# Hybrid transformer block with pooling, convolution, gated recurrence and squared-ReLU MLP

A Trainium2 kernel in Tile, and a series of changes to it. Each change is traced through the code, then its result is given.

The kernel handles the sequence in four chunks and walks a fixed list `items` of input (`W`), output (`O`), MLP up (`U`) and MLP down (`D`) products on TensorE, with every float32 operand split into a high and a low part. `Weights` streams weight blocks through raw tiles of tag `wr` and split tiles of tag `wh`, a fixed distance ahead of their use. The up product is a seven-product block scheme on halves of weights and activations, using weight sums that `gen_sums` stores in DRAM. Norms, convolutions, the recurrence, pooling and gating are Python generators mainly on VectorE and ScalarE, which `pump` and `need` interleave between the products. Tile orders all engines through the tiles they read and write, and each tag has a fixed number of slots.

## The inputs

The reference program's inputs, by name, type and shape:

~~~text
x: float32 [1, 2048, 1024]
meta_tokens: float32 [16, 1024]
mix_norm_g: float32 [1, 1024]
w_in: float32 [1, 1024, 1792]
pool_w: float32 [1, 4, 64, 64]
pool_scale: float32 [1, 256]
convb_dw_w: float32 [1, 31, 256]
convb_dw_b: float32 [1, 256]
convb_ln_g: float32 [1, 256]
convb_ln_b: float32 [1, 256]
convb_pw_w: float32 [1, 256, 256]
rg_conv_w: float32 [1, 4, 512]
rg_conv_b: float32 [1, 512]
rg_w_a: float32 [1, 8, 64, 64]
rg_b_a: float32 [1, 512]
rg_w_x: float32 [1, 8, 64, 64]
rg_b_x: float32 [1, 512]
rg_lambda: float32 [1, 512]
w_out: float32 [1, 1024, 1024]
mlp_norm_g: float32 [1, 1024]
w_up: float32 [1, 1024, 4096]
w_down: float32 [1, 4096, 1024]
final_norm_g: float32 [1024]
~~~

## The kernel

This version passes the check below.

~~~python
import numpy as np
import concourse.bass as bass
import concourse.bacc as bacc
import concourse.tile as tile
from concourse import mybir
from concourse.bass_utils import run_bass_kernel_spmd
F32 = mybir.dt.float32
F32R = mybir.dt.float32r
AF = mybir.ActivationFunctionType
ALU = mybir.AluOpType
P = 128
D = 1024
KB = D // P
NT = 512
NCH = 4
META = 16
W0 = NT + META
FG = 4
EPS = 1e-6
CONVK = 31
HLB = 1
TB = 5
HB = 14
NU = D * 4 // (2 * P)
WR = 4
WH = 5
FR = 4
LA_SPLIT = WH
LA_DMA = WH + WR
SBF = 3
PAT0 = (0,1,2,2)
PAT1 = (0,1,2)
BUD0 = 5000
BUD_U = 150
BUD_D = 3000
GELU_C = 0.7978845608028654
_VECS = [
    ("g1", 8), ("g2", 8), ("gf", 8), ("psc", 2), ("lam", 4), ("ba", 4), ("bx", 4),
    ("rcb", 4), ("cb", 2), ("lng", 2), ("lnb", 2), ("rcw", 16), ("cw", 62),
]
_VOFF = {}
_o = 0
for _n, _c in _VECS:
    _VOFF[_n] = (_o, _c)
    _o += _c
NVEC = _o
_WORDER = (
    [("bv", 0, 2), ("bg", 0, 4), ("bv", 1, 3), ("bg", 1, 5)]
    + [("cx", i, 10 + i) for i in range(4)]
    + [("ua", i, i) for i in range(2)]
    + [("z", i, 6 + i) for i in range(4)]
)
def build(nc, tc, x0, xr, w_in, w_out, w_fold, w_up, w_down, vecs, gates, pools, pws, out):
    V = nc.vector
    A = nc.scalar
    T = nc.tensor
    from contextlib import ExitStack
    es = ExitStack()
    sb = es.enter_context(tc.tile_pool(name="sb", bufs=1))
    pm = es.enter_context(tc.tile_pool(name="pm", bufs=5, space=bass.MemoryType.PSUM))
    pb = es.enter_context(tc.tile_pool(name="pb", bufs=3, space=bass.MemoryType.PSUM))
    dp = es.enter_context(tc.tile_pool(name="dp", bufs=1, space=bass.MemoryType.DRAM))
    uid = [0]
    def nm(s):
        uid[0] += 1
        return f"{s}_{uid[0]}"
    def t_(tag, cols, bufs, dt=F32):
        shape = [P] + (list(cols) if isinstance(cols, (list, tuple)) else [cols])
        return sb.tile(shape, dt, name=nm(tag), tag=tag, bufs=bufs)
    def ps_main():
        return pm.tile([P, NT], F32, name=nm("pm"), tag="pm")
    def ps_back():
        return pb.tile([P, NT], F32, name=nm("pb"), tag="pb")
    def split(hi, lo, src):
        A.activation(out=hi, in_=src, func=AF.Copy)
        V.tensor_tensor(out=lo, in0=src, in1=hi.bitcast(F32), op=ALU.subtract)
    vec = t_("vec", NVEC, 1)
    nc.sync.dma_start(out=vec, in_=vecs)
    def vc(name, i=0):
        o, _ = _VOFF[name]
        return vec[:, o + i : o + i + 1]
    def vr(name):
        o, n = _VOFF[name]
        return vec[:, o : o + n]
    ones = t_("ones", P, 1, F32R)
    V.memset(ones.bitcast(F32), 1.0)
    eps = t_("eps", 1, 1)
    V.memset(eps, EPS)
    invw = []
    for b, (w0, w1) in enumerate(((2, 4), (8, 16))):
        invw.append((1.0 / w0, 1.0 / w1))
    cst = {}
    wo_fold = dp.tile([KB, P, 512], F32, name="wo_fold", tag="wo_fold")
    sums = [dp.tile([P, 2048], F32, name=f"sums_{u}", tag=f"sums_{u}") for u in range(NU)]
    def w_raw(src, tag="xr", bufs=2):
        n = src.shape[-1]
        t = t_(tag, 512, bufs)[:, :n]
        nc.sync.dma_start(out=t, in_=src)
        return t
    def split_to(hi, lo, raw, scale=None):
        if scale is None:
            split(hi, lo, raw)
        else:
            A.activation(out=hi, in_=raw, func=AF.Copy, scale=scale)
            V.scalar_tensor_tensor(out=lo, in0=raw, scalar=scale, in1=hi.bitcast(F32), op0=ALU.mult, op1=ALU.subtract)
    def f_tile(raw, scale=None):
        t = t_("hl", (2, W0), HLB, F32R)[:, :, :512]
        split_to(t[:, 0], t[:, 1], raw, scale)
        return t
    def gen_fold():
        pl, pw = b_tile(), b_tile()
        r1, r2 = w_raw(pools), w_raw(pws)
        split(pl[:, 0, :256], pl[:, 1, :256], r1)
        split(pw[:, 0, :512], pw[:, 1, :512], r2)
        yield 1300
        def store(ps, k, nh):
            t = t_("s", W0, SBF)[:, :NT]
            A.activation(out=t, in_=ps, func=AF.Copy)
            nc.sync.dma_start(
                out=wo_fold[nh * 4 : nh * 4 + 4, :, k * P : (k + 1) * P].rearrange("j p c -> p j c"),
                in_=t.rearrange("p (j c) -> p j c", j=4),
            )
        for nh in range(2):
            for b in range(2):
                w = f_tile(w_raw(w_fold[b][:, nh * 512 : nh * 512 + 512]), vc("psc", b))
                ps = ps_back()
                mm3(ps, [(pl[:, 0, b * P : (b + 1) * P], pl[:, 1, b * P : (b + 1) * P], w[:, 0], w[:, 1])])
                store(ps, b, nh)
                yield 750
            pss = [ps_back() for _ in range(2)]
            for j in range(2):
                w = f_tile(w_raw(w_fold[2 + j][:, nh * 512 : nh * 512 + 512]))
                for i in range(2):
                    m0 = j * 256 + i * P
                    mm3(pss[i], [(pw[:, 0, m0 : m0 + P], pw[:, 1, m0 : m0 + P], w[:, 0], w[:, 1])], j == 0, j == 1)
                yield 700
            for i in range(2):
                store(pss[i], 2 + i, nh)
            yield 0
    def gen_sums(u):
        a11, a12, a21, a22 = (t_(t, W0, n)[:, :512] for t, n in (("s", SBF), ("t", TB), ("t", TB), ("s", SBF)))
        for t, m, c0 in ((a21, 1, 0), (a22, 1, 512), (a11, 0, 0), (a12, 0, 512)):
            nc.sync.dma_start(out=t, in_=w_up[2 * u + m][:, c0 : c0 + 512])
        yield 0
        V.tensor_tensor(out=a22, in0=a21, in1=a22, op=ALU.add)
        V.tensor_tensor(out=a21, in0=a11, in1=a21, op=ALU.subtract)
        nc.sync.dma_start(out=sums[u][:, 1536:2048], in_=a22)
        nc.sync.dma_start(out=sums[u][:, 1024:1536], in_=a21)
        yield 1400
        V.tensor_tensor(out=a11, in0=a22, in1=a11, op=ALU.subtract)
        V.tensor_tensor(out=a12, in0=a12, in1=a11, op=ALU.subtract)
        nc.sync.dma_start(out=sums[u][:, 0:512], in_=a11)
        nc.sync.dma_start(out=sums[u][:, 512:1024], in_=a12)
        yield 1400
    def load_consts():
        hl = t_("c_gw", (2, 1024), 1, F32R)
        for c0 in (0, 512):
            split(hl[:, 0, c0 : c0 + 512], hl[:, 1, c0 : c0 + 512], w_raw(gates[:, c0 : c0 + 512]))
        cst["gw"] = hl
        yield 1500
        lam = vr("lam")
        s = t_("sp", (8, 4), 1)
        al, e, den, w, w2, q, m = (s[:, i, :] for i in range(7))
        V.tensor_scalar(out=al, in0=lam, scalar1=-1.0, scalar2=None, op0=ALU.mult)
        V.tensor_scalar(out=m, in0=al, scalar1=0.0, scalar2=None, op0=ALU.max)
        V.tensor_tensor(out=al, in0=al, in1=lam, op=ALU.max)
        A.activation(out=e, in_=al, func=AF.Exp, scale=-1.0)
        V.tensor_scalar(out=den, in0=e, scalar1=2.0, scalar2=None, op0=ALU.add)
        V.reciprocal(den, den)
        V.tensor_tensor(out=w, in0=e, in1=den, op=ALU.mult)
        V.tensor_tensor(out=w2, in0=w, in1=w, op=ALU.mult)
        NTERM = 10
        V.tensor_scalar(out=q, in0=w2, scalar1=1.0 / (2 * NTERM + 1), scalar2=1.0 / (2 * NTERM - 1), op0=ALU.mult, op1=ALU.add)
        for i in range(NTERM - 2, -1, -1):
            V.tensor_tensor(out=q, in0=q, in1=w2, op=ALU.mult)
            V.tensor_scalar(out=q, in0=q, scalar1=1.0 / (2 * i + 1), scalar2=None, op0=ALU.add)
        V.tensor_tensor(out=q, in0=q, in1=w, op=ALU.mult)
        V.scalar_tensor_tensor(out=q, in0=q, scalar=2.0, in1=m, op0=ALU.mult, op1=ALU.add)
        csp = t_("csp", (2, 4), 1)
        V.tensor_scalar(out=csp[:, 0, :], in0=q, scalar1=-8.0, scalar2=None, op0=ALU.mult)
        V.tensor_scalar(out=csp[:, 1, :], in0=q, scalar1=4.0, scalar2=None, op0=ALU.mult)
        cst["csp"] = csp
        yield 2500
    tail_b = [t_(f"tlb{i}", 30, 1) for i in range(2)]
    tail_a = [t_(f"tla{i}", 16, 1) for i in range(2)]
    tail_x = [t_(f"tlx{i}", 3, 1) for i in range(4)]
    state = [t_(f"st{i}", 1, 1) for i in range(4)]
    class Weights:
        def __init__(self, srcs):
            self.srcs = srcs
            self.raw = {}
            self.hl = {}
            self.nd = 0
            self.ns = 0
        def dma(self, n):
            while self.nd < min(n, len(self.srcs)):
                self.raw[self.nd] = w_raw(self.srcs[self.nd](), "wr", WR)
                self.nd += 1
        def split(self, n):
            while self.ns < min(n, len(self.srcs)):
                self.dma(self.ns + 1)
                t = t_("wh", (2, 512), WH, F32R)
                split(t[:, 0], t[:, 1], self.raw.pop(self.ns))
                self.hl[self.ns] = t
                self.ns += 1
        def ahead(self, n):
            self.split(n + LA_SPLIT)
            self.dma(n + LA_DMA)
    PRODS = ((0, 0), (0, 1), (1, 0))
    def mm_tile(w, rhs, subs):
        pss = [ps_main() for _ in subs]
        for k in range(KB):
            for j, (a, b) in enumerate(PRODS):
                for ps, (s0, s1) in zip(pss, subs):
                    T.matmul(
                        ps[:, : s1 - s0], w[k // 4][:, a, (k % 4) * P : (k % 4 + 1) * P], rhs[k][:, b, s0:s1],
                        start=(k == 0 and j == 0), stop=(k == KB - 1 and j == 2),
                    )
        return pss
    def mm_block(ps, w, op):
        for k in range(4):
            for j, (a, b) in enumerate(PRODS):
                T.matmul(
                    ps, w[:, a, k * P : (k + 1) * P], op[k // 2][:, b, (k % 2) * 256 : (k % 2) * 256 + 256],
                    start=(k == 0 and j == 0), stop=(k == 3 and j == 2),
                )
    def mm3(ps, pairs, first=True, last=True):
        n = len(pairs)
        for q, (wh, wl, rh, rl) in enumerate(pairs):
            T.matmul(ps, wh, rh, start=(first and q == 0), stop=False)
            T.matmul(ps, wh, rl, start=False, stop=False)
            T.matmul(ps, wl, rh, start=False, stop=(last and q == n - 1))
    def split_new(src):
        n = src.shape[-1]
        hl = t_("hl", (2, W0), HLB, F32R)
        hi, lo = hl[:, 0, :n], hl[:, 1, :n]
        split(hi, lo, src)
        return hi, lo
    def colsum(src):
        n = src.shape[-1]
        hi, lo = split_new(src)
        ps = ps_back()
        T.matmul(ps[:, :n], ones, hi, start=True, stop=False)
        T.matmul(ps[:, :n], ones, lo, start=False, stop=True)
        return ps
    def rsqrt_of(pss, bounds, scale):
        rs = t_("rs", W0, 2)
        for ps, (c0, c1) in zip(pss, bounds):
            A.activation(out=rs[:, c0:c1], in_=ps[:, : c1 - c0], func=AF.Sqrt, bias=eps, scale=scale)
        c0, c1 = bounds[0][0], bounds[-1][1]
        V.reciprocal(rs[:, c0:c1], rs[:, c0:c1])
        return rs
    def add_square(ss, src, c0, c1, first):
        if first:
            A.activation(out=ss[:, c0:c1], in_=src, func=AF.Square)
        else:
            sq = t_("fr", W0, FR)
            A.activation(out=sq[:, c0:c1], in_=src, func=AF.Square)
            V.tensor_tensor(out=ss[:, c0:c1], in0=ss[:, c0:c1], in1=sq[:, c0:c1], op=ALU.add)
    class Chunk:
        pass
    ch = []
    for c in range(NCH):
        o = Chunk()
        o.c = c
        o.tw = W0 if c == 0 else NT
        o.off = META if c == 0 else 0
        o.ub, o.cx, o.z, o.ua = {}, {}, {}, {}
        o.y = {}
        o.done = set()
        o.held, o.tiles = [], {}
        ch.append(o)
    def subs_of(o, full=True):
        if o.c == 0:
            return [(0, 264), (264, 528)] if full else [(META, W0)]
        return [(0, NT)]
    def a_tile():
        return t_("U", (2, NT), 8, F32R)
    def b_tile():
        return t_("H", (2, W0), HB, F32R)
    def gen_x0(o):
        o.x = []
        tw = o.tw
        raws = []
        for k in range(KB):
            raw = t_("s", W0, SBF) if k < 3 else t_("t", W0, TB)
            nc.sync.dma_start(out=raw, in_=x0[k])
            raws.append(raw)
            if k == 0:
                wts.dma(2)
        for k in range(KB):
            hl = b_tile()
            if k == 0:
                wts.split(2)
            A.activation(out=hl[:, 0, :], in_=raws[k], func=AF.Copy, scale=vc("g1", k))
            V.scalar_tensor_tensor(out=hl[:, 1, :], in0=raws[k], scalar=vc("g1", k), in1=hl[:, 0, :].bitcast(F32), op0=ALU.mult, op1=ALU.subtract)
            o.x.append(hl)
        yield 0
        pss = [ps_back() for _ in subs_of(o)]
        for k in range(KB):
            sq = t_("fr", W0, FR)
            A.activation(out=sq, in_=raws[k], func=AF.Square)
            for ps, (s0, s1) in zip(pss, subs_of(o)):
                T.matmul(ps[:, : s1 - s0], ones.bitcast(F32), sq[:, s0:s1], start=(k == 0), stop=(k == KB - 1))
        o.rs1 = rsqrt_of(pss, subs_of(o), 1.0 / D)
        yield 0
    def gen_x(o):
        o.x = []
        if o.c > 1:
            ss = t_("ss", W0, 2)
        for k in range(KB):
            hl = a_tile()
            raw = t_("xr", NT, 2)
            nc.sync.dma_start(out=raw, in_=xr[o.c - 1, k])
            if o.c > 1:
                add_square(ss, raw, 0, NT, k == 0)
            split_to(hl[:, 0], hl[:, 1], raw, vc("g1", k))
            o.x.append(hl)
            yield 1300
        if o.c > 1:
            o.rs1 = rsqrt_of([colsum(ss[:, :NT])], subs_of(o), 1.0 / D)
            yield 3500
    def gen_late(o):
        ss = t_("ss", W0, 2)
        for k in range(KB):
            raw = t_("xr", NT, 2)
            nc.sync.dma_start(out=raw, in_=xr[o.c - 1, k])
            add_square(ss, raw, 0, NT, k == 0)
            yield 620
        o.rs1 = rsqrt_of([colsum(ss[:, :NT])], subs_of(o), 1.0 / D)
        yield 3500
        for kind, i, t in o.held:
            evac_w(o, kind, i, [t])
            yield 700
    def ptile(o, kind, i):
        if o.c == 0:
            return t_("H", 542, HB) if kind == "z" else t_("h", 542, 10)
        cols, bufs = {"bv": (542, 2), "cx": (531, 4), "z": (NT, 4), "ua": (W0, 2)}[kind]
        return t_("P" + kind, cols, bufs)
    def evac_w(o, kind, i, pss):
        c, tw = o.c, o.tw
        subs = subs_of(o, kind != "z")
        def scaled(dst, d0):
            base = subs[0][0]
            for ps, (s0, s1) in zip(pss, subs):
                V.tensor_tensor(out=dst[:, d0 + s0 - base : d0 + s1 - base], in0=ps[:, : s1 - s0], in1=o.rs1[:, s0:s1], op=ALU.mult)
        late = c == 1
        if late and pss[0] is not None and not hasattr(o, "rs1"):
            d0 = {"bv": 30, "cx": 3, "z": 0, "ua": META, "bg": 0}[kind]
            t = t_("h", 542, 10) if kind == "bg" else ptile(o, kind, i)
            A.activation(out=t[:, d0 : d0 + NT], in_=pss[0], func=AF.Copy)
            o.held.append((kind, i, t[:, d0 : d0 + NT]))
            o.tiles[kind, i] = t
            return
        def get():
            return o.tiles[kind, i] if late else ptile(o, kind, i)
        if kind == "bv":
            o.ub[i] = t = get()
            scaled(t, 30 - o.off)
        elif kind == "bg":
            t = o.ub[i]
            b0 = 30 - o.off
            g = o.tiles[kind, i] if late else t_("s", W0, SBF)
            scaled(g, 0)
            A.activation(out=g[:, :tw], in_=g[:, :tw], func=AF.Sigmoid)
            V.tensor_tensor(out=t[:, b0 : b0 + tw], in0=t[:, b0 : b0 + tw], in1=g[:, :tw], op=ALU.mult)
            if c == 0:
                V.memset(t[:, 0:b0], 0.0)
            else:
                V.tensor_copy(t[:, 0:30], tail_b[i])
            if c < NCH - 1:
                V.tensor_copy(tail_b[i], t[:, 512:542])
            o.done.add(("ub", i))
        elif kind == "cx":
            o.cx[i] = t = get()
            scaled(t, 3)
            if c == 0:
                V.memset(t[:, 0:3], 0.0)
            else:
                V.tensor_copy(t[:, 0:3], tail_x[i])
            if c < NCH - 1:
                V.tensor_copy(tail_x[i], t[:, tw : tw + 3])
            o.done.add(("cx", i))
        elif kind == "z":
            o.z[i] = t = get()
            scaled(t, 0)
            o.done.add(("z", i))
        else:
            o.ua[i] = t = get()
            scaled(t, META - o.off)
            if c > 0:
                V.tensor_copy(t[:, 0:META], tail_a[i])
            if c < NCH - 1:
                V.tensor_copy(tail_a[i], t[:, NT:W0])
            o.done.add(("ua", i))
    def gen_pool(o, b):
        u = o.ua[b]
        lo_half, up_half = slice(0, 64), slice(64, 128)
        s2 = t_("s", W0, SBF)
        V.tensor_tensor(out=s2[:, 1:W0], in0=u[:, 1:W0], in1=u[:, 0 : W0 - 1], op=ALU.add)
        yield 620
        s4 = t_("s", W0, SBF)
        if b == 0:
            V.tensor_tensor(out=s4[up_half, 3:W0], in0=s2[up_half, 3:W0], in1=s2[up_half, 1 : W0 - 2], op=ALU.add)
            yield 620
        else:
            V.tensor_tensor(out=s4[:, 3:W0], in0=s2[:, 3:W0], in1=s2[:, 1 : W0 - 2], op=ALU.add)
            yield 620
            V.tensor_tensor(out=s2[:, 7:W0], in0=s4[:, 7:W0], in1=s4[:, 3 : W0 - 4], op=ALU.add)
            yield 620
            V.tensor_tensor(out=s4[up_half, 15:W0], in0=s2[up_half, 15:W0], in1=s2[up_half, 7 : W0 - 8], op=ALU.add)
            yield 620
        V.scalar_tensor_tensor(out=u[lo_half, META:W0], in0=s2[lo_half, META:W0], scalar=invw[b][0], in1=u[lo_half, META:W0], op0=ALU.mult, op1=ALU.subtract)
        V.scalar_tensor_tensor(out=u[up_half, META:W0], in0=s4[up_half, META:W0], scalar=invw[b][1], in1=u[up_half, META:W0], op0=ALU.mult, op1=ALU.subtract)
        yield 1300
        o.y[b] = u[:, META:W0]
    def gen_taps(o, i):
        a = t_("ca", NT, 2)
        if not hasattr(o, "acc"):
            o.acc = {}
        o.acc[i] = a
        A.activation(out=a, in_=o.ub[i][:, 0:NT], func=AF.Identity, scale=vc("cw", i * CONVK), bias=vc("cb", i))
        yield 0
        for k in range(1, CONVK):
            V.scalar_tensor_tensor(out=a, in0=o.ub[i][:, k : k + NT], scalar=vc("cw", i * CONVK + k), in1=a, op0=ALU.mult, op1=ALU.add)
            yield 670
        o.done.add(("taps", i))
    def gen_ln(o):
        acc = [o.acc[0], o.acc[1]]
        sq = [o.ub[0], o.ub[1]]
        V.tensor_tensor(out=sq[0][:, :NT], in0=acc[0], in1=acc[1], op=ALU.add)
        ps = colsum(sq[0][:, :NT])
        yield 1250
        for i in range(2):
            V.scalar_tensor_tensor(out=acc[i], in0=ps, scalar=-1.0 / 256.0, in1=acc[i], op0=ALU.mult, op1=ALU.add)
            A.activation(out=sq[i][:, :NT], in_=acc[i], func=AF.Square)
        yield 1250
        V.tensor_tensor(out=sq[0][:, :NT], in0=sq[0][:, :NT], in1=sq[1][:, :NT], op=ALU.add)
        ps = colsum(sq[0][:, :NT])
        yield 1250
        rs = rsqrt_of([ps], [(0, NT)], 1.0 / 256.0)
        yield 3300
        for i in range(2):
            V.tensor_tensor(out=acc[i], in0=acc[i], in1=rs[:, :NT], op=ALU.mult)
            A.activation(out=acc[i], in_=acc[i], func=AF.Identity, scale=vc("lng", i), bias=vc("lnb", i))
            A.activation(out=sq[i][:, :NT], in_=acc[i], func=AF.Sigmoid)
            V.tensor_tensor(out=acc[i], in0=acc[i], in1=sq[i][:, :NT], op=ALU.mult)
            o.y[2 + i] = acc[i]
        yield 2500
    def gen_rg(o, i):
        c, tw = o.c, o.tw
        u = o.cx[i]
        R = slice(0, tw)
        xc = t_("t", W0, TB)
        A.activation(out=xc[:, R], in_=u[:, 0:tw], func=AF.Identity, scale=vc("rcw", i * 4), bias=vc("rcb", i))
        for k in range(1, 4):
            V.scalar_tensor_tensor(out=xc[:, R], in0=u[:, k : k + tw], scalar=vc("rcw", i * 4 + k), in1=xc[:, R], op0=ALU.mult, op1=ALU.add)
            yield 670
        hi, lo = split_new(xc[:, R])
        w = cst["gw"]
        r = t_("t", W0, TB)
        g = t_("t", W0, TB)
        for q, (dst, bias) in enumerate(((r, "ba"), (g, "bx"))):
            for s0, s1 in subs_of(o):
                ps = ps_back()
                o_ = q * 512 + i * P
                mm3(ps[:, : s1 - s0], [(w[:, 0, o_ : o_ + P], w[:, 1, o_ : o_ + P], hi[:, s0:s1], lo[:, s0:s1])])
                A.activation(out=dst[:, s0:s1], in_=ps[:, : s1 - s0], func=AF.Sigmoid, bias=vc(bias, i))
        yield 620
        csp = cst["csp"]
        a = t_("t", W0, TB)
        A.activation(out=a[:, R], in_=r[:, R], func=AF.Exp, scale=csp[:, 0, i : i + 1])
        s = r
        A.activation(out=s[:, R], in_=r[:, R], func=AF.Tanh, scale=csp[:, 1, i : i + 1])
        V.tensor_tensor(out=g[:, R], in0=g[:, R], in1=xc[:, R], op=ALU.mult)
        rt = xc
        A.activation(out=rt[:, R], in_=s[:, R], func=AF.Sqrt)
        yield 620
        V.scalar_tensor_tensor(out=s[:, R], in0=a[:, R], scalar=1.0, in1=s[:, R], op0=ALU.add, op1=ALU.mult)
        A.activation(out=s[:, R], in_=s[:, R], func=AF.Copy, scale=-1.0, bias=1.0)
        yield 660
        V.scalar_tensor_tensor(out=rt[:, R], in0=a[:, R], scalar=1.0, in1=rt[:, R], op0=ALU.add, op1=ALU.mult)
        yield 660
        V.tensor_tensor(out=rt[:, R], in0=rt[:, R], in1=g[:, R], op=ALU.mult)
        yield 620
        V.tensor_tensor_scan(out=u[:, R], data0=s[:, R], data1=rt[:, R], initial=(0.0 if c == 0 else state[i]), op0=ALU.mult, op1=ALU.add)
        if c < NCH - 1:
            V.tensor_copy(state[i], u[:, tw - 1 : tw])
        o.done.add(("rg", i))
        yield 700
    def gen_gelu(o, i):
        z = o.z[i]
        q = t_("s", W0, SBF)
        A.activation(out=q[:, :NT], in_=z[:, :NT], func=AF.Square)
        A.activation(out=q[:, :NT], in_=q[:, :NT], func=AF.Copy, scale=0.044715, bias=1.0)
        V.tensor_tensor(out=q[:, :NT], in0=q[:, :NT], in1=z[:, :NT], op=ALU.mult)
        A.activation(out=q[:, :NT], in_=q[:, :NT], func=AF.Tanh, scale=GELU_C)
        yield 620
        V.scalar_tensor_tensor(out=z[:, :NT], in0=q[:, :NT], scalar=1.0, in1=z[:, :NT], op0=ALU.add, op1=ALU.mult)
        o.done.add(("gelu", i))
        yield 660
    def gen_gate(o, i):
        z, hs = o.z[i], o.cx[i]
        V.scalar_tensor_tensor(out=z[:, :NT], in0=z[:, :NT], scalar=0.5, in1=hs[:, o.off : o.off + NT], op0=ALU.mult, op1=ALU.mult)
        o.y[4 + i] = z[:, :NT]
        yield 670
    class Lane:
        def __init__(self, todo):
            self.todo = todo
            self.cur = None
        def step(self, done):
            while True:
                if self.cur is None:
                    for n, (cond, make) in enumerate(self.todo):
                        if cond <= done:
                            self.cur = make()
                            self.todo.pop(n)
                            break
                    else:
                        return None
                try:
                    return next(self.cur)
                except StopIteration:
                    self.cur = None
        def empty(self):
            return self.cur is None and not self.todo
    class Mix:
        def __init__(self, o):
            self.o = o
            rest = []
            for i in range(4):
                rest.append(({("cx", i)}, lambda i=i: gen_rg(o, i)))
                if i % 2 == 1:
                    rest.append(({("ua", i // 2)}, lambda i=i: gen_pool(o, i // 2)))
            for i in range(4):
                rest.append(({("z", i)}, lambda i=i: gen_gelu(o, i)))
                rest.append(({("rg", i), ("gelu", i)}, lambda i=i: gen_gate(o, i)))
            self.lanes = [
                Lane([({("ub", 0)}, lambda: gen_taps(o, 0)), ({("taps", 0), ("taps", 1)}, lambda: gen_ln(o))]),
                Lane([({("ub", 1)}, lambda: gen_taps(o, 1))]),
                Lane(rest),
            ]
            if o.c == 1:
                self.lanes.append(Lane([(set(), lambda: gen_late(o))]))
            self.turn = 0
        def step(self):
            pat = PAT0 if self.o.c == 0 else PAT1
            want = pat[self.turn % len(pat)]
            if not self.lanes[-1].empty() and self.o.c == 1:
                want = len(self.lanes) - 1
            seen = -1
            while seen != len(self.o.done):
                seen = len(self.o.done)
                for n in [want] + [m for m in range(len(self.lanes)) if m != want]:
                    v = self.lanes[n].step(self.o.done)
                    if v is not None:
                        self.turn += 1
                        return v
            return None
        def empty(self):
            return all(l.empty() for l in self.lanes)
    def gen_ysplit(o, n=KB):
        o.u = {}
        while len(o.u) < KB:
            ready = [k for k in o.y if k not in o.u]
            if not ready:
                yield None
                continue
            k = ready[0]
            hl = b_tile()
            split(hl[:, 0, :NT], hl[:, 1, :NT], o.y[k])
            o.u[k] = hl
            yield 620
    def htile(o, j):
        if o.c == NCH - 1 and j >= 4:
            return t_("Pcx", 531, 4)
        if o.c == NCH - 1 and j >= 2:
            return t_("Pua", W0, 2)
        return t_("h", 542, 10)
    def evac_o(o, j, ps):
        if j == 0:
            o.h = []
            o.ss2 = t_("ss", W0, 2)
        raw = t_("xr", NT, 2)
        nc.sync.dma_start(out=raw, in_=(x0[j, :, META:W0] if o.c == 0 else xr[o.c - 1, j]))
        h = htile(o, j)
        V.tensor_tensor(out=h[:, :NT], in0=ps, in1=raw, op=ALU.add)
        add_square(o.ss2, h[:, :NT], 0, NT, j == 0)
        o.h.append(h)
    def gen_norm2(o):
        rs = rsqrt_of([colsum(o.ss2[:, :NT])], [(0, NT)], 1.0 / D)
        yield 3300
        o.u2 = ops = {n: [b_tile(), b_tile()] for n in ("B11", "T2", "T3", "T1", "B21", "T4", "B22")}
        free = [("s", SBF)] * SBF + [("t", TB)] * TB
        def norm(p, khalf, thalf):
            tag, n = free.pop()
            dst = t_(tag, W0, n)[:, :NT]
            c0 = thalf * 256
            for q in range(2):
                k = khalf * 4 + p * 2 + q
                V.scalar_tensor_tensor(
                    out=dst[:, q * 256 : q * 256 + 256], in0=o.h[k][:, c0 : c0 + 256], scalar=vc("g2", k),
                    in1=rs[:, c0 : c0 + 256], op0=ALU.mult, op1=ALU.mult,
                )
            return dst
        def sub(dst, x, y):
            V.tensor_tensor(out=dst, in0=x, in1=y, op=ALU.subtract)
        def put(n, p, raw):
            t = ops[n][p]
            split(t[:, 0, :NT], t[:, 1, :NT], raw)
        b11, b12, t1, b22, t2 = [], [], [], [], []
        for p in range(2):
            b11.append(norm(p, 0, 0))
            put("B11", p, b11[p])
            yield 1700
        for p in range(2):
            b12.append(norm(p, 0, 1))
            sub(b11[p], b12[p], b11[p])
            t1.append(b11[p])
            yield 1700
        for p in range(2):
            b22.append(norm(p, 1, 1))
            t2.append(t_(*(lambda g: (g[0], W0, g[1]))(free.pop()))[:, :NT])
            sub(t2[p], b22[p], t1[p])
            put("T2", p, t2[p])
            yield 2400
        for p in range(2):
            sub(b12[p], b22[p], b12[p])
            put("T3", p, b12[p])
            yield 1400
        free += [("s", SBF)] * SBF + [("t", TB)] * TB
        for p in range(2):
            put("T1", p, t1[p])
            yield 700
        for p in range(2):
            b21 = norm(p, 1, 0)
            put("B21", p, b21)
            sub(t2[p], b21, t2[p])
            put("T4", p, t2[p])
            yield 3000
        for p in range(2):
            put("B22", p, b22[p])
        yield 1400
    def up_unit(o, u, h0):
        fa, fb = a_tile(), a_tile()
        o.f += [fa, fb]
        ra, rb = t_("fr", W0, FR)[:, :NT], t_("fr", W0, FR)[:, :NT]
        lft, rgt = slice(0, 256), slice(256, 512)
        order = ("B11", "T2", "T3", "T1", "B21", "T4", "B22")
        nxt = [h0]
        def product():
            h = nxt[0]
            nxt[0] += 1
            wts.ahead(h)
            ps = ps_main()
            mm_block(ps[:, :256], wts.hl.pop(h), o.u2[order[h - h0]])
            return ps[:, :256]
        def q_tile():
            return t_("q", 256, 4)
        def add(out, ps, x):
            V.tensor_tensor(out=out, in0=ps, in1=x, op=ALU.add)
        p1, q, q7, s5 = (q_tile() for _ in range(4))
        A.activation(out=p1, in_=product(), func=AF.Copy)
        add(q, product(), p1)
        add(q7, product(), q)
        ps = product()
        add(rb[:, rgt], ps, q7)
        add(s5, ps, q)
        add(ra[:, lft], product(), p1)
        add(rb[:, lft], product(), q7)
        A.activation(out=rb, in_=rb, func=AF.Relu)
        add(ra[:, rgt], product(), s5)
        A.activation(out=ra, in_=ra, func=AF.Relu)
        for f, r in ((fb, rb), (fa, ra)):
            A.activation(out=f[:, 0], in_=r, func=AF.Square)
            A.activation(out=r, in_=r, func=AF.Square)
            V.tensor_tensor(out=f[:, 1], in0=r, in1=f[:, 0].bitcast(F32), op=ALU.subtract)
    def evac_d(o, g, j, ps, s0, s1):
        h = o.h[j][:, s0:s1]
        V.tensor_tensor(out=h, in0=h, in1=ps[:, : s1 - s0], op=ALU.add)
        if g == FG - 1:
            if j == 0 and s0 == 0:
                o.ssf = t_("ss", W0, 2)
            add_square(o.ssf, h, s0, s1, j == 0)
    def gen_final(o, s0, s1):
        rs = rsqrt_of([colsum(o.ssf[:, s0:s1])], [(s0, s1)], 1.0 / D)
        yield 3300
        for k in range(KB):
            h = o.h[k][:, s0:s1]
            V.scalar_tensor_tensor(out=h, in0=h, scalar=vc("gf", k), in1=rs[:, s0:s1], op0=ALU.mult, op1=ALU.mult)
            nc.sync.dma_start(out=out[o.c, k, :, s0:s1], in_=h)
            yield 660
    urgent = []
    mixes = []
    def step():
        while urgent:
            try:
                v = next(urgent[0])
                if v is not None:
                    return v
                break
            except StopIteration:
                urgent.pop(0)
        while mixes:
            v = mixes[0].step()
            if v is None and mixes[0].empty():
                mixes.pop(0)
                continue
            return v
        return None
    credit = [0.0]
    def pump(budget):
        credit[0] = min(credit[0], 0) + budget
        while credit[0] > 0:
            v = step()
            if v is None:
                break
            credit[0] -= v
    def need(g):
        while g in urgent:
            try:
                if next(urgent[0]) is None:
                    step_mix = mixes[0].step()
                    assert step_mix is not None or mixes[0].empty()
            except StopIteration:
                urgent.pop(0)
    def need_mix():
        while mixes:
            if mixes[0].step() is None:
                assert mixes[0].empty()
                mixes.pop(0)
    full = (0, NT)
    items = []
    for b in range(14):
        items.append(("W", 0, b, full))
        if b >= 4:
            items.append(("W", 1, b, full))
    items.append(("W", 1, 2, full))
    items.extend(("O", 0, j, full) for j in range(KB))
    items.extend(("W", 1, b, full) for b in (3, 0, 1))
    for c in range(NCH):
        for g in range(FG):
            items.extend(("U", c, g * 4 + j, full) for j in range(4))
            down = [("D", c, g * KB + j, full) for j in range(KB)]
            if g < FG - 1 or c < 2:
                items.extend(down)
            elif c == 2:
                items.extend(down[:4])
                items.extend(("O", 3, j, full) for j in range(KB))
                items.extend(down[4:])
            else:
                for half in ((0, 256), (256, 512)):
                    items.extend(("D", c, g * KB + j, half) for j in range(KB))
        if c < 2:
            items.extend(("O", c + 1, j, full) for j in range(KB))
            items.extend(("W", c + 2, b, full) for b in range(14))
    def sources(it):
        kind, c, j, _ = it
        if kind == "U":
            m1, m2, s = w_up[2 * j], w_up[2 * j + 1], sums[j]
            aps = (
                (m1, 0), (s, 0), (s, 1024), (s, 1536), (m1, 512), (m2, 512), (s, 512),
            )
            return ("U", j), [lambda a=a, c0=c0: a[:, c0 : c0 + 512] for a, c0 in aps]
        if kind == "W":
            a = w_in[_WORDER[j][2]]
        elif kind == "D":
            a = w_down[j // KB, j % KB]
        else:
            return ("O", j), [lambda: wo_fold[j], lambda: w_out[j]]
        return (kind, a.offset if hasattr(a, "offset") else j, j), [lambda a=a, c0=c0: a[:, c0 : c0 + 512] for c0 in (0, 512)]
    srcs, windex, last = [], [], None
    for it in items:
        key, aps = sources(it)
        if it[0] == "W":
            key = ("W", _WORDER[it[2]][2])
        if key != last:
            first = len(srcs)
            srcs.extend(aps)
            last = key
        windex.append(first)
    wts = Weights(srcs)
    gx = {c: (gen_x if c else gen_x0)(ch[c]) for c in range(NCH)}
    gy = {c: gen_ysplit(ch[c]) for c in range(NCH)}
    gn = {c: gen_norm2(ch[c]) for c in range(NCH)}
    next(gx[0])
    mixes.append(Mix(ch[0]))
    for n, it in enumerate(items):
        kind, c, j, (s0, s1) = it
        o = ch[c]
        if kind == "W":
            need(gx[c])
        elif kind == "O" and j == 0:
            if c == 0:
                urgent.append(gy[0])
            need(gy[c])
            need_mix()
        elif kind == "U":
            need(gn[c])
        wi = windex[n]
        if kind != "U":
            wts.ahead(wi)
            w = [wts.hl[wi], wts.hl[wi + 1]]
            if n + 1 == len(items) or windex[n + 1] != wi:
                del wts.hl[wi], wts.hl[wi + 1]
        if kind == "W":
            wk, i, _ = _WORDER[j]
            if n == 0:
                pss = mm_tile(w, o.x, subs_of(o, wk != "z"))
                for _ in gx[0]:
                    pass
                evac_w(o, wk, i, pss)
                urgent.append(gx[1])
                urgent.append(load_consts())
                urgent.append(gen_fold())
                continue
            evac_w(o, wk, i, mm_tile(w, o.x, subs_of(o, wk != "z")))
        elif kind == "O":
            evac_o(o, j, mm_tile(w, o.u, [full])[0])
            if j == 0 and c == 0:
                urgent.extend(gen_sums(u) for u in range(4))
            if j == KB - 1:
                urgent.append(gn[c])
        elif kind == "U":
            if j % 4 == 0:
                o.f = []
            up_unit(o, j, wi)
            if j == 0 and c + 1 < NCH:
                mixes.append(Mix(ch[c + 1]))
            if c == 0 and j % 4 == 3 and j < NU - 1:
                urgent.extend(gen_sums(u) for u in range(j + 1, j + 5))
            if j == NU - 1 and c + 1 < NCH:
                need_mix()
                urgent.append(gy[c + 1])
        else:
            ps = mm_tile(w, o.f, [(s0, s1)])[0]
            evac_d(o, j // KB, j % KB, ps, s0, s1)
            if j == FG * KB - 1:
                urgent.append(gen_final(o, s0, s1))
                if c + 2 < NCH:
                    urgent.append(gx[c + 2])
        pump({"U": BUD_U, "D": BUD_D}.get(kind, BUD0))
    while step() is not None:
        pass
    es.close()
def _blockdiag(w):
    n = w.shape[0] // 2
    r = np.zeros((P, n, P), w.dtype)
    for i in range(n):
        r[:64, i, :64] = w[2 * i]
        r[64:, i, 64:] = w[2 * i + 1]
    return r
def _chan(v):
    return np.ascontiguousarray(np.reshape(v, (-1, P)).T)
def _layout(inputs):
    a = {k: np.asarray(v) for k, v in inputs.items()}
    x = a["x"][0]
    first = np.concatenate([a["meta_tokens"], x[:NT]], axis=0)
    x0 = first.T.reshape(KB, P, W0)
    xr = x[NT:].reshape(NCH - 1, NT, KB, P).transpose(0, 2, 3, 1)
    def wt(w):
        k, m = w.shape
        return w.reshape(k // P, P, m // P, P).transpose(2, 1, 0, 3).reshape(m // P, P, (k // P) * P)
    w_down = a["w_down"][0].reshape(FG, KB, P, KB, P).transpose(0, 3, 2, 1, 4).reshape(FG, KB, P, D)
    cw = a["convb_dw_w"][0]
    rcw = a["rg_conv_w"][0]
    cols = {
        "g1": _chan(a["mix_norm_g"][0]), "g2": _chan(a["mlp_norm_g"][0]), "gf": _chan(a["final_norm_g"]),
        "psc": _chan(a["pool_scale"][0]), "lam": _chan(a["rg_lambda"][0]), "ba": _chan(a["rg_b_a"][0]),
        "bx": _chan(a["rg_b_x"][0]), "rcb": _chan(a["rg_conv_b"][0]), "cb": _chan(a["convb_dw_b"][0]),
        "lng": _chan(a["convb_ln_g"][0]), "lnb": _chan(a["convb_ln_b"][0]),
        "rcw": rcw.reshape(4, 4, P).transpose(2, 1, 0).reshape(P, 16),
        "cw": cw.reshape(CONVK, 2, P).transpose(2, 1, 0).reshape(P, 2 * CONVK),
    }
    vecs = np.concatenate([cols[n] for n, _ in _VECS], axis=1)
    gates = np.concatenate([_blockdiag(a["rg_w_a"][0]), _blockdiag(a["rg_w_x"][0])], axis=1).reshape(P, 1024)
    pools = _blockdiag(a["pool_w"][0].transpose(0, 2, 1)).reshape(P, 256)
    pws = a["convb_pw_w"][0].T.reshape(2, P, 256).transpose(1, 0, 2).reshape(P, 512)
    w_out = a["w_out"][0]
    arrs = {
        "x0": x0, "xr": xr, "w_in": wt(a["w_in"][0]), "w_out": wt(w_out[512:]), "w_fold": w_out[:512].reshape(4, P, D), "w_up": wt(a["w_up"][0]),
        "w_down": w_down, "vecs": vecs, "gates": gates, "pools": pools, "pws": pws,
    }
    return {k: np.ascontiguousarray(v) for k, v in arrs.items()}
_SHAPES = {
    "x0": (KB, P, W0), "xr": (NCH - 1, KB, P, NT), "w_in": (14, P, D), "w_out": (KB, P, 512), "w_fold": (4, P, D), "w_up": (32, P, D),
    "w_down": (FG, KB, P, D), "vecs": (P, NVEC), "gates": (P, 1024), "pools": (P, 256), "pws": (P, 512),
}
def _program():
    nc = bacc.Bacc("TRN2", target_bir_lowering=False, num_devices=1, dynamic_dma_scratch_size=1024)
    args = [nc.dram_tensor("d_" + n, list(s), F32, kind="ExternalInput").ap() for n, s in _SHAPES.items()]
    out = nc.dram_tensor("d_out", [NCH, KB, P, NT], F32, kind="ExternalOutput").ap()
    with tile.TileContext(nc) as tc:
        build(nc, tc, *args, out)
    return nc
def kernel(**inputs):
    arrs = _layout(inputs)
    nc = _program()
    r = run_bass_kernel_spmd(nc, [{"d_" + n: v for n, v in arrs.items()}], core_ids=[0])
    y = r.results[0]["d_out"]
    return np.ascontiguousarray(y.transpose(0, 3, 1, 2)).reshape(1, NCH * NT, D)
~~~

## The check

Each version is built for the chip and then run in the instruction-level simulator with its race detector on. The run must end, and the outputs must be finite and agree with the reference within bounds. A version can fail by a data race (a PSUM bank conflict among them), a semaphore race, a deadlock, NaN or inf, wrong values, a read of memory that it has not written, or a refusal by the build. The simulator fills memory that was never written with NaN and refuses most reads of bytes that still belong to an earlier tile. Tile gives a tile its slot at its first write; tiles of one tag take their slots in the order in which the code first writes them, while other ready work may be reordered; a deadlock over slots is found when the kernel is built.

## Change 1, to the kernel above

~~~diff
--- before.py
+++ after.py
@@ -22,8 +22,8 @@
 TB = 5
 HB = 14
 NU = D * 4 // (2 * P)
-WR = 4
-WH = 5
+WR = 6
+WH = 4
 FR = 4
 LA_SPLIT = WH
 LA_DMA = WH + WR
@@ -57,8 +57,9 @@
     from contextlib import ExitStack
     es = ExitStack()
     sb = es.enter_context(tc.tile_pool(name="sb", bufs=1))
-    pm = es.enter_context(tc.tile_pool(name="pm", bufs=5, space=bass.MemoryType.PSUM))
-    pb = es.enter_context(tc.tile_pool(name="pb", bufs=3, space=bass.MemoryType.PSUM))
+    pm = es.enter_context(tc.tile_pool(name="pm", bufs=4, space=bass.MemoryType.PSUM))
+    pw = es.enter_context(tc.tile_pool(name="pw", bufs=1, space=bass.MemoryType.PSUM))
+    pb = es.enter_context(tc.tile_pool(name="pb", bufs=2, space=bass.MemoryType.PSUM))
     dp = es.enter_context(tc.tile_pool(name="dp", bufs=1, space=bass.MemoryType.DRAM))
     uid = [0]
     def nm(s):
~~~

The change gives `wr` six slots and `wh` four, with `LA_SPLIT` and `LA_DMA` following, and it cuts `pm` to four banks and `pb` to two while adding a one-buffer PSUM pool `pw`. Two things are to be checked: whether four `wh` slots cover every pair in use and every tile split ahead, and whether two `pb` banks serve all tiles that `gen_fold`, `gen_ln` and `gen_rg` hold.

`ahead(n)` splits up to `n + LA_SPLIT`, now n+4, and loads up to n+10. A `W`, `O` or `D` item at `wi` has tiles `wi` to `wi+3`: its own pair and one pair ahead, four in all. In `up_unit` the range is h to h+3. Tile `wi+4` is split by a later `ahead`, after the code has issued every matmul that reads `wi`, so its slot can come free. Loads not yet split are n+4 to n+9, six, which is `WR`. Two more `wr` slots add 4 KiB and one fewer `wh` slot removes 4 KiB, so SBUF use is unchanged.

`gen_fold` keeps two `pss` across `yield 700`. It stays at `urgent[0]`, which `step` serves before any mix, so no other `ps_back()` is written until `store` has read both. `gen_x0` also takes two and runs through without a break.

`gen_ln` keeps one `ps` over a yield. `gen_rg` reads each bank with its Sigmoid before taking another, and every remaining `colsum` is read by `rsqrt_of` in the same statement. That makes two at most. In `pm`, `mm_tile` takes at most two banks and `product` one, and the code evacuates them before it takes more, so four serve. The banks are 4 + 2, and `pw` has no tile.

Verdict: it passes the check.

Result: the version passed the check.

## Change 2, to the kernel above

~~~diff
--- before.py
+++ after.py
@@ -254,7 +254,7 @@
         if first:
             A.activation(out=ss[:, c0:c1], in_=src, func=AF.Square)
         else:
-            sq = t_("fr", W0, FR)
+            sq = t_("m", W0, 2)
             A.activation(out=sq[:, c0:c1], in_=src, func=AF.Square)
             V.tensor_tensor(out=ss[:, c0:c1], in0=ss[:, c0:c1], in1=sq[:, c0:c1], op=ALU.add)
     class Chunk:
@@ -298,7 +298,7 @@
         yield 0
         pss = [ps_back() for _ in subs_of(o)]
         for k in range(KB):
-            sq = t_("fr", W0, FR)
+            sq = t_("m", W0, 2)
             A.activation(out=sq, in_=raws[k], func=AF.Square)
             for ps, (s0, s1) in zip(pss, subs_of(o)):
                 T.matmul(ps[:, : s1 - s0], ones.bitcast(F32), sq[:, s0:s1], start=(k == 0), stop=(k == KB - 1))
~~~

The change moves the squares of `add_square` and `gen_x0` from the tag `fr` to a new tag `m` with two slots of `W0` columns, and leaves `FR` at four. Two things are to be checked: whether the SBUF of a partition holds the two `m` slots beside all the other tags, and whether each `m` slot is released by its reader before the second next square needs it.

Pool `sb` reserves, for each tag, its slots at the size of the largest tile. Per partition `H` takes 14 × 4224 = 59136 bytes, `U` 32768, `h` 21760 with padding, `wh` 20480, `t` 10560, `Pcx` 8576, `fr` 8448, and `wr`, `Pz` and `c_gw` 8192 each. The remaining tags, from `s` at 6336 down to the small constants, add 41728, so the pool already needs 228032 bytes.

The new tag `m` adds 2 × 528 × 4 = 4224 bytes. Nothing shrinks in return, because `ra` and `rb` still use `fr` with `FR` at four. The sum is 232256 bytes. A trn2 partition has 224 KiB of active memory, 229376 bytes, and `dynamic_dma_scratch_size=1024` takes part of that. The pool cannot be placed.

In `add_square` the `V.tensor_tensor` that reads `sq` directly follows its Square, and in `gen_x0` the matmuls of one `k` read it before the next square is written. Two slots would rotate without a wait that cannot end. The refusal comes from the size alone, while the kernel is being built.

Verdict: the build refuses it.

Result: the version was refused by the build.

~~~text
ValueError: Not enough space for pool "sb" with 226.8125 kb per partition, max_allocated=0 in MemoryType.SB. There was 222.8740234375 kb per partition left
  Pool allocated at kernel.py:59
  line 898, in kernel: nc = _program()
  line 894, in _program: build(nc, tc, *args, out)
  line 845, in build: es.close()
~~~

## Change 3, to the kernel above

~~~diff
--- before.py
+++ after.py
@@ -745,9 +745,9 @@
             if g < FG - 1 or c < 2:
                 items.extend(down)
             elif c == 2:
-                items.extend(down[:4])
+                items.extend(down[:2])
                 items.extend(("O", 3, j, full) for j in range(KB))
-                items.extend(down[4:])
+                items.extend(down[2:])
             else:
                 for half in ((0, 256), (256, 512)):
                     items.extend(("D", c, g * KB + j, half) for j in range(KB))
@@ -759,7 +759,7 @@
         if kind == "U":
             m1, m2, s = w_up[2 * j], w_up[2 * j + 1], sums[j]
             aps = (
-                (m1, 0), (s, 0), (s, 1024), (s, 1536), (m1, 512), (m2, 512), (s, 512),
+                (m1, 0), (m1, 512), (s, 0), (s, 1536), (s, 1024), (s, 512), (m2, 512),
             )
             return ("U", j), [lambda a=a, c0=c0: a[:, c0 : c0 + 512] for a, c0 in aps]
         if kind == "W":
~~~

The change places the `O` items of the last chunk after two instead of four of chunk 2's final `D` items, and it reorders the seven weight blocks that `sources` lists for a `U` item. Two things are to be checked: whether each block reaches the operand that `order` in `up_unit` pairs with it, and whether the tiles that the earlier `O` items need can be free by then.

`up_unit` takes weight tiles in the order of `sources` and multiplies tile `h` by `o.u2[order[h - h0]]`. `order` still reads `("B11", "T2", "T3", "T1", "B21", "T4", "B22")`. In the new list the first entry, `(m1, 0)`, meets B11 and the fourth, `(s, 1536)`, meets T1, both as intended. The other five are crossed: `(m1, 512)` meets T2, `(s, 0)` meets T3, `(s, 1024)` meets B21, `(s, 512)` meets T4 and `(m2, 512)` meets B22.

The additions in `up_unit` are unchanged. `ra[:, lft]` should be A11·B11 + A12·B21, but its second term now uses `(s, 1024)`, which `gen_sums` stored as A11 − A21. The other three quarters receive crossed products too. All shapes agree, so nothing stops the run.

Chunk 3's `O` items follow the last `U` of chunk 2, where `need_mix()` has emptied the mix. That `U` also issued the last reads of the fourteen `u2` tiles, so `gen_ysplit` gets its eight `H` slots. The two `ss` slots hold `ssf` and `ss2`. The earlier position is harmless, but every chunk's MLP output is wrong.

Verdict: it gives wrong values.

Result: the version gave wrong values.

~~~text
output 0 (1, 2048, 1024): relative error 1.180e+00 (under 2e-2 is asked for); farthest at (0, 1642, 928): 2.887481212615967 for -4.267658710479736
~~~

## Change 4, on top of change 1

~~~diff
--- before.py
+++ after.py
@@ -22,8 +22,8 @@
 TB = 5
 HB = 14
 NU = D * 4 // (2 * P)
-WR = 6
-WH = 4
+WR = 4
+WH = 5
 FR = 4
 LA_SPLIT = WH
 LA_DMA = WH + WR
@@ -218,12 +218,24 @@
                         start=(k == 0 and j == 0), stop=(k == KB - 1 and j == 2),
                     )
         return pss
+    def mm_pair(ws, rhs, sub):
+        s0, s1 = sub
+        pss = [ps_main() for _ in ws]
+        for ks in (range(KB - 2), range(KB - 2, KB)):
+            for w, ps in zip(ws, pss):
+                for k in ks:
+                    for j, (a, b) in enumerate(PRODS):
+                        T.matmul(
+                            ps[:, : s1 - s0], w[k // 4][:, a, (k % 4) * P : (k % 4 + 1) * P], rhs[k][:, b, s0:s1],
+                            start=(k == 0 and j == 0), stop=(k == KB - 1 and j == 2),
+                        )
+        return pss
     def mm_block(ps, w, op):
         for k in range(4):
             for j, (a, b) in enumerate(PRODS):
                 T.matmul(
                     ps, w[:, a, k * P : (k + 1) * P], op[k // 2][:, b, (k % 2) * 256 : (k % 2) * 256 + 256],
-                    start=(k == 0 and j == 0), stop=(k == 3 and j == 2),
+                    start=(first and k == 0 and j == 0), stop=(k == 3 and j == 2),
                 )
     def mm3(ps, pairs, first=True, last=True):
         n = len(pairs)
@@ -645,37 +657,42 @@
     def up_unit(o, u, h0):
         fa, fb = a_tile(), a_tile()
         o.f += [fa, fb]
-        ra, rb = t_("fr", W0, FR)[:, :NT], t_("fr", W0, FR)[:, :NT]
-        lft, rgt = slice(0, 256), slice(256, 512)
-        order = ("B11", "T2", "T3", "T1", "B21", "T4", "B22")
+        ra, rb, t2 = (t_("fr", W0, FR)[:, :NT] for _ in range(3))
+        p1 = t_("q", 256, 2)
+        order = ("B11", "B21", "T2", "T1", "T3", "B22", "T4")
         nxt = [h0]
-        def product():
+        def product(ps):
             h = nxt[0]
             nxt[0] += 1
             wts.ahead(h)
-            ps = ps_main()
-            mm_block(ps[:, :256], wts.hl.pop(h), o.u2[order[h - h0]])
-            return ps[:, :256]
-        def q_tile():
-            return t_("q", 256, 4)
-        def add(out, ps, x):
-            V.tensor_tensor(out=out, in0=ps, in1=x, op=ALU.add)
-        p1, q, q7, s5 = (q_tile() for _ in range(4))
-        A.activation(out=p1, in_=product(), func=AF.Copy)
-        add(q, product(), p1)
-        add(q7, product(), q)
-        ps = product()
-        add(rb[:, rgt], ps, q7)
-        add(s5, ps, q)
-        add(ra[:, lft], product(), p1)
-        add(rb[:, lft], product(), q7)
-        A.activation(out=rb, in_=rb, func=AF.Relu)
-        add(ra[:, rgt], product(), s5)
-        A.activation(out=ra, in_=ra, func=AF.Relu)
-        for f, r in ((fb, rb), (fa, ra)):
+            mm_block(ps, wts.hl.pop(h), o.u2[order[h - h0]])
+        def add2(out, ps, x):
+            V.tensor_tensor(
+                out=out.rearrange("p (a c) -> p a c", a=2), in0=ps.rearrange("p (a c) -> p a c", a=2),
+                in1=x.unsqueeze(1).broadcast_to([P, 2, 256]), op=ALU.add,
+            )
+        def square(f, r):
+            A.activation(out=r, in_=r, func=AF.Relu)
             A.activation(out=f[:, 0], in_=r, func=AF.Square)
             A.activation(out=r, in_=r, func=AF.Square)
             V.tensor_tensor(out=f[:, 1], in0=r, in1=f[:, 0].bitcast(F32), op=ALU.subtract)
+        px, py, pz = ps_main(), ps_main(), pw.tile([P, 1024], F32, name=nm("pw"), tag="pw")
+        product(px[:, :256])
+        A.activation(out=p1, in_=px[:, :256], func=AF.Copy)
+        product(py[:, :256])
+        product(py[:, 256:])
+        add2(ra, py, p1)
+        q = ra[:, 256:]
+        product(pz[:, 512:768])
+        product(pz[:, 768:])
+        add2(t2, pz[:, 512:], q)
+        px = ps_main()
+        product(px[:, :256])
+        V.tensor_tensor(out=q, in0=px[:, :256], in1=t2[:, :256], op=ALU.add)
+        square(fa, ra)
+        product(pz[:, 256:512])
+        add2(rb, pz[:, 256:768], t2[:, 256:])
+        square(fb, rb)
     def evac_d(o, g, j, ps, s0, s1):
         h = o.h[j][:, s0:s1]
         V.tensor_tensor(out=h, in0=h, in1=ps[:, : s1 - s0], op=ALU.add)
@@ -746,9 +763,9 @@
             if g < FG - 1 or c < 2:
                 items.extend(down)
             elif c == 2:
-                items.extend(down[:4])
+                items.extend(down[:2])
                 items.extend(("O", 3, j, full) for j in range(KB))
-                items.extend(down[4:])
+                items.extend(down[2:])
             else:
                 for half in ((0, 256), (256, 512)):
                     items.extend(("D", c, g * KB + j, half) for j in range(KB))
@@ -760,7 +777,7 @@
         if kind == "U":
             m1, m2, s = w_up[2 * j], w_up[2 * j + 1], sums[j]
             aps = (
-                (m1, 0), (s, 0), (s, 1024), (s, 1536), (m1, 512), (m2, 512), (s, 512),
+                (m1, 0), (m1, 512), (s, 0), (s, 1536), (s, 1024), (s, 512), (m2, 512),
             )
             return ("U", j), [lambda a=a, c0=c0: a[:, c0 : c0 + 512] for a, c0 in aps]
         if kind == "W":
@@ -786,6 +803,7 @@
     gn = {c: gen_norm2(ch[c]) for c in range(NCH)}
     next(gx[0])
     mixes.append(Mix(ch[0]))
+    held_ps = []
     for n, it in enumerate(items):
         kind, c, j, (s0, s1) = it
         o = ch[c]
@@ -799,6 +817,18 @@
         elif kind == "U":
             need(gn[c])
         wi = windex[n]
+        if kind == "D" and j % KB == 1 and held_ps:
+            evac_d(o, j // KB, j % KB, held_ps.pop(), s0, s1)
+            pump(BUD_D)
+            continue
+        if kind == "D" and j % KB == 0 and s0 == 0:
+            wts.ahead(wi)
+            ws = [[wts.hl.pop(wi + 2 * i + q) for q in range(2)] for i in range(2)]
+            pss = mm_pair(ws, o.f, (s0, s1))
+            evac_d(o, j // KB, 0, pss[0], s0, s1)
+            held_ps.append(pss[1])
+            pump(BUD_D)
+            continue
         if kind != "U":
             wts.ahead(wi)
             w = [wts.hl[wi], wts.hl[wi + 1]]
@@ -891,7 +921,7 @@
     nc = bacc.Bacc("TRN2", target_bir_lowering=False, num_devices=1, dynamic_dma_scratch_size=1024)
     args = [nc.dram_tensor("d_" + n, list(s), F32, kind="ExternalInput").ap() for n, s in _SHAPES.items()]
     out = nc.dram_tensor("d_out", [NCH, KB, P, NT], F32, kind="ExternalOutput").ap()
-    with tile.TileContext(nc) as tc:
+    with tile.TileContext(nc, schedule_with_timeline_sim=True) as tc:
         build(nc, tc, *args, out)
     return nc
 def kernel(**inputs):
~~~

The change rebuilds `up_unit` around paired half-bank products and a two-bank `pz`, reorders its weights and operands, pairs the first two `D` tiles through `mm_pair` and `held_ps`, and turns on `schedule_with_timeline_sim`. Two things are to be checked: whether `first` in `mm_block` is bound and true at each call, and whether the halves of `py` and `pz` stay intact until `add2` reads them.

`mm_block(ps, w, op)` has no parameter or local called `first`, so the name resolves to the enclosing `build`, which sets `first = len(srcs)` in its loop over `items`. That loop has ended before any `up_unit` runs. It leaves the position of the last `D` item's sources, a positive integer, so `start` is true exactly at `k == 0 and j == 0`.

Each half of `py` is a complete group of twelve matmuls. The second half's `start` clears the bank's written-bits but, by the Trainium skill's PSUM page, not its data, and nothing adds to the first half afterwards. `pz` is 4 KiB, two banks: columns 512 to 1023 fill the second, and `pz[:, 256:512]` lies in the first. Its `start` thus leaves 512:768 alone for `add2(rb, pz[:, 256:768], t2[:, 256:])`. With one `pw` slot, the next `pz` waits for that read. The banks are 4 + 2 + 2 = 8.

`order` and `aps` now agree entry by entry, A12 with B21 and A22 with T4 among them. `t2` takes the former `s5` and `q7`, so `ra` and `rb` end as the former sums. `mm_pair` uses two `pm` banks and four of five `wh` tiles, and `held_ps` passes its second bank to the next `D` item.

Verdict: it passes the check.

Result: the version passed the check.

## Change 5, to the kernel above

~~~diff
--- before.py
+++ after.py
@@ -25,8 +25,8 @@
 WR = 4
 WH = 5
 FR = 4
-LA_SPLIT = WH
-LA_DMA = WH + WR
+LA_SPLIT = 2
+LA_DMA = 6
 SBF = 3
 PAT0 = (0,1,2,2)
 PAT1 = (0,1,2)
@@ -92,9 +92,9 @@
     cst = {}
     wo_fold = dp.tile([KB, P, 512], F32, name="wo_fold", tag="wo_fold")
     sums = [dp.tile([P, 2048], F32, name=f"sums_{u}", tag=f"sums_{u}") for u in range(NU)]
-    def w_raw(src, tag="xr", bufs=2):
+    def w_raw(src):
         n = src.shape[-1]
-        t = t_(tag, 512, bufs)[:, :n]
+        t = t_("wr", 512, WR)[:, :n]
         nc.sync.dma_start(out=t, in_=src)
         return t
     def split_to(hi, lo, raw, scale=None):
@@ -103,8 +103,8 @@
         else:
             A.activation(out=hi, in_=raw, func=AF.Copy, scale=scale)
             V.scalar_tensor_tensor(out=lo, in0=raw, scalar=scale, in1=hi.bitcast(F32), op0=ALU.mult, op1=ALU.subtract)
-    def f_tile(raw, scale=None):
-        t = t_("hl", (2, W0), HLB, F32R)[:, :, :512]
+    def w_tile(raw, scale=None):
+        t = t_("wh", (2, 512), WH, F32R)
         split_to(t[:, 0], t[:, 1], raw, scale)
         return t
     def gen_fold():
@@ -122,14 +122,14 @@
             )
         for nh in range(2):
             for b in range(2):
-                w = f_tile(w_raw(w_fold[b][:, nh * 512 : nh * 512 + 512]), vc("psc", b))
+                w = w_tile(w_raw(w_fold[b][:, nh * 512 : nh * 512 + 512]), vc("psc", b))
                 ps = ps_back()
                 mm3(ps, [(pl[:, 0, b * P : (b + 1) * P], pl[:, 1, b * P : (b + 1) * P], w[:, 0], w[:, 1])])
                 store(ps, b, nh)
                 yield 750
             pss = [ps_back() for _ in range(2)]
             for j in range(2):
-                w = f_tile(w_raw(w_fold[2 + j][:, nh * 512 : nh * 512 + 512]))
+                w = w_tile(w_raw(w_fold[2 + j][:, nh * 512 : nh * 512 + 512]))
                 for i in range(2):
                     m0 = j * 256 + i * P
                     mm3(pss[i], [(pw[:, 0, m0 : m0 + P], pw[:, 1, m0 : m0 + P], w[:, 0], w[:, 1])], j == 0, j == 1)
@@ -194,14 +194,12 @@
             self.ns = 0
         def dma(self, n):
             while self.nd < min(n, len(self.srcs)):
-                self.raw[self.nd] = w_raw(self.srcs[self.nd](), "wr", WR)
+                self.raw[self.nd] = w_raw(self.srcs[self.nd]())
                 self.nd += 1
         def split(self, n):
             while self.ns < min(n, len(self.srcs)):
                 self.dma(self.ns + 1)
-                t = t_("wh", (2, 512), WH, F32R)
-                split(t[:, 0], t[:, 1], self.raw.pop(self.ns))
-                self.hl[self.ns] = t
+                self.hl[self.ns] = w_tile(self.raw.pop(self.ns))
                 self.ns += 1
         def ahead(self, n):
             self.split(n + LA_SPLIT)
@@ -217,12 +215,12 @@
                         start=(k == 0 and j == 0), stop=(k == KB - 1 and j == 2),
                     )
         return pss
-    def mm_block(ps, w, op):
+    def mm_block(ps, w, op, first=True):
         for k in range(4):
             for j, (a, b) in enumerate(PRODS):
                 T.matmul(
                     ps, w[:, a, k * P : (k + 1) * P], op[k // 2][:, b, (k % 2) * 256 : (k % 2) * 256 + 256],
-                    start=(k == 0 and j == 0), stop=(k == 3 and j == 2),
+                    start=(first and k == 0 and j == 0), stop=(k == 3 and j == 2),
                 )
     def mm3(ps, pairs, first=True, last=True):
         n = len(pairs)
@@ -648,29 +646,36 @@
         lft, rgt = slice(0, 256), slice(256, 512)
         order = ("B11", "T2", "T3", "T1", "B21", "T4", "B22")
         nxt = [h0]
-        def product():
+        def product(ps, first=True):
             h = nxt[0]
             nxt[0] += 1
             wts.ahead(h)
-            ps = ps_main()
-            mm_block(ps[:, :256], wts.hl.pop(h), o.u2[order[h - h0]])
-            return ps[:, :256]
+            mm_block(ps[:, :256], wts.hl.pop(h), o.u2[order[h - h0]], first)
         def q_tile():
             return t_("q", 256, 4)
-        def add(out, ps, x):
-            V.tensor_tensor(out=out, in0=ps, in1=x, op=ALU.add)
-        p1, q, q7, s5 = (q_tile() for _ in range(4))
-        A.activation(out=p1, in_=product(), func=AF.Copy)
-        add(q, product(), p1)
-        add(q7, product(), q)
-        ps = product()
-        add(rb[:, rgt], ps, q7)
-        add(s5, ps, q)
-        add(ra[:, lft], product(), p1)
-        add(rb[:, lft], product(), q7)
+        pa = ps_main()
+        product(pa)
+        p1 = q_tile()
+        A.activation(out=p1, in_=pa[:, :256], func=AF.Copy)
+        pp = ps_main()
+        product(pp)
+        q = q_tile()
+        V.tensor_tensor(out=q, in0=pp[:, :256], in1=p1, op=ALU.add)
+        pd = ps_main()
+        product(pd)
+        q7 = q_tile()
+        V.tensor_tensor(out=q7, in0=pd[:, :256], in1=q, op=ALU.add)
+        pc = ps_main()
+        product(pc)
+        V.tensor_tensor(out=rb[:, rgt], in0=pc[:, :256], in1=q7, op=ALU.add)
+        product(pa, False)
+        A.activation(out=ra[:, lft], in_=pa[:, :256], func=AF.Relu)
+        product(pd, False)
+        V.tensor_tensor(out=rb[:, lft], in0=pd[:, :256], in1=q, op=ALU.add)
+        product(pc, False)
+        V.tensor_tensor(out=ra[:, rgt], in0=pc[:, :256], in1=q, op=ALU.add)
         A.activation(out=rb, in_=rb, func=AF.Relu)
-        add(ra[:, rgt], product(), s5)
-        A.activation(out=ra, in_=ra, func=AF.Relu)
+        A.activation(out=ra[:, rgt], in_=ra[:, rgt], func=AF.Relu)
         for f, r in ((fb, rb), (fa, ra)):
             A.activation(out=f[:, 0], in_=r, func=AF.Square)
             A.activation(out=r, in_=r, func=AF.Square)
~~~

The change shortens the weight look-ahead, sends all `w_raw` loads through `wr` and the `w` tiles of `gen_fold` through `wh`, and accumulates three `up_unit` products in PSUM. Two things are to be checked: whether `gen_fold` can obtain its `wr` and `wh` slots while `Weights` holds loads not yet split, and whether second products without `start` add to the sums kept in `pa`, `pd` and `pc`.

`ahead(n)` now splits to n+2 and loads to n+6, so `Weights` keeps four unsplit loads, all of `wr`. At chunk 0's fifth `W` item `wi` is 8: sources 0 to 9 are split, and 10 to 13 hold the four slots. Three earlier pumps gave 15000 against 10400 for `gx[1]`, 4000 for `load_consts` and 1300 for the first step of `gen_fold`. The pump after this item therefore reaches `w_tile(w_raw(w_fold[b]...` with `b` 0.

That load needs one of the four slots. Each is released by its source's split into a `wh` tile, which the code writes from `ahead(10)` on, after the `wh` tile of `gen_fold`. Tiles of one tag are first written in code order, and the `wh` tile of `gen_fold` needs the waiting load. The circle is closed. Later matmuls starve, so in `evac_o` two `xr` tiles stay held and a third waits.

The loads of `gates`, `pools` and `pws` escaped because they split into `c_gw` and `H`. A second fault, `product(pa, False)` on a stopped group, lies behind this one: slots are resolved at build time.

Verdict: it deadlocks.

Result: the version deadlocked.

~~~text
DeadlockException: Deadlock detected!
Tile xr_320_1995 (needed by I-1996, InstDMACopy from kernel.py::583) is waiting for a slot of tag 'xr' of pool 'sb' (bufs=2); all of that tag's slots are held by xr_289_1849, xr_304_1921.
Tile wr_107_604 (needed by I-605, InstDMACopy from kernel.py::98) is waiting for a slot of tag 'wr' of pool 'sb' (bufs=4); all of that tag's slots are held by wr_102_545, wr_103_547, wr_86_426, wr_87_428.
If the tiles on a line above must be live at the same time, raise bufs= for their tag or give some of them another tag.
  line 903, in kernel: nc = _program()
  line 898, in _program: with tile.TileContext(nc) as tc:
~~~
